# A change to a kernel

A Trainium2 kernel in Tile. Each change is traced through the code before it is run; then its result is given, and at the end why.

## The inputs

From the reference program:

~~~python
D_MODEL = 1024
BATCH = 1
SEQ = 256
DEPTH = 2
N_A_LAYERS = DEPTH // 2
N_B_LAYERS = DEPTH - N_A_LAYERS
MEM_TOKENS = 256
D_FF = 2816
HEAD_DIM = 64
MEM_HEADS = 4
MEM_WIDTH = MEM_HEADS * HEAD_DIM
MLSTM_HEADS = 4
MLSTM_HEAD_DIM = 192
MLSTM_WIDTH = MLSTM_HEADS * MLSTM_HEAD_DIM
MLSTM_CHUNK = 128
CONV_WIDTH = 4
DILATED_GROUPS = ((128, 1), (512, 4), (2048, 16))
HEADS_PER_GROUP = 4
N_DIL_HEADS = HEADS_PER_GROUP * len(DILATED_GROUPS)
DIL_WIDTH = N_DIL_HEADS * HEAD_DIM
A_IN_WIDTH = 4 * MLSTM_WIDTH + 2 * MLSTM_HEADS + MEM_WIDTH
B_IN_WIDTH = DIL_WIDTH + MEM_WIDTH
NUM_BUCKETS = 32
MAX_DISTANCE = 2048
RMS_EPS = 1e-6
NEG_INF = -1e30
ATTN_SCALE = HEAD_DIM ** -0.5
kernel_name = 'yoco_mlstm_dilated_macaron_hybrid'
_drawn_inputs = setup_inputs
def setup_inputs(seed: int = 0) -> dict:
    key = jax.random.key(seed)
    ks = iter(jax.random.split(key, 40))
    nrm = lambda shape, scale: jax.random.normal(next(ks), shape, jnp.float32) * scale
    gain = lambda shape: 1.0 + nrm(shape, 0.02)
    D, F = D_MODEL, D_FF
    return {
        'x': nrm((BATCH, SEQ, D), 1.0),
        'mem': nrm((BATCH, MEM_TOKENS, D), 1.0),
        'ffn1_norm': gain((DEPTH, D)),
        'ffn1_w_gate': nrm((DEPTH, D, F), D ** -0.5),
        'ffn1_w_up': nrm((DEPTH, D, F), D ** -0.5),
        'ffn1_w_down': nrm((DEPTH, F, D), F ** -0.5),
        'ffn2_norm': gain((DEPTH, D)),
        'ffn2_w_gate': nrm((DEPTH, D, F), D ** -0.5),
        'ffn2_w_up': nrm((DEPTH, D, F), D ** -0.5),
        'ffn2_w_down': nrm((DEPTH, F, D), F ** -0.5),
        'mix_norm': gain((DEPTH, D)),
        'mem_norm': gain((DEPTH, D)),
        'w_mem_kv': nrm((DEPTH, D, 2 * MEM_WIDTH), D ** -0.5),
        'mem_q_norm': gain((DEPTH, HEAD_DIM)),
        'mem_k_norm': gain((DEPTH, HEAD_DIM)),
        'a_w_in': nrm((N_A_LAYERS, D, A_IN_WIDTH), D ** -0.5),
        'a_conv': nrm((N_A_LAYERS, CONV_WIDTH, 2 * MLSTM_WIDTH), CONV_WIDTH ** -0.5),
        'a_gate_bias': jnp.concatenate([nrm((N_A_LAYERS, MLSTM_HEADS), 0.1),
                                        3.0 + nrm((N_A_LAYERS, MLSTM_HEADS), 0.5)], axis=-1),
        'a_h_norm': gain((N_A_LAYERS, MLSTM_HEADS, MLSTM_HEAD_DIM)),
        'a_w_out': nrm((N_A_LAYERS, MLSTM_WIDTH + MEM_WIDTH, D), (MLSTM_WIDTH + MEM_WIDTH) ** -0.5),
        'b_w_q': nrm((N_B_LAYERS, D, B_IN_WIDTH), D ** -0.5),
        'b_q_norm': gain((N_B_LAYERS, HEAD_DIM)),
        'b_w_out': nrm((N_B_LAYERS, DIL_WIDTH + MEM_WIDTH, D), (DIL_WIDTH + MEM_WIDTH) ** -0.5),
        'kv_norm': gain((D,)),
        'w_kv': nrm((D, 2 * DIL_WIDTH), D ** -0.5),
        'kv_k_norm': gain((HEAD_DIM,)),
        'rel_bias': nrm((NUM_BUCKETS, N_DIL_HEADS), 0.3),
    }
def setup_inputs(seed=0):
    import zlib
    import numpy as np
    out = dict(_drawn_inputs(seed))
    spreads = {}
    factors = {'ffn1_norm': 4.447,
     'ffn2_norm': 5.416,
     'mix_norm': 3.933,
     'mem_norm': 8.0,
     'mem_q_norm': 8.0,
     'mem_k_norm': 8.0,
     'a_h_norm': 6.461,
     'b_q_norm': 8.0,
     'kv_norm': 8.0,
     'kv_k_norm': 8.0,
     'rel_bias': 2.822}
    for name, (base, spread) in spreads.items():
        noise = np.random.default_rng([zlib.crc32(name.encode()), seed]).standard_normal(out[name].shape)
        drawn = base * np.exp(spread * noise) if base else spread * noise
        out[name] = __import__('jax').numpy.asarray(drawn.astype(out[name].dtype))
    for name, factor in factors.items():
        out[name] = (out[name] * factor).astype(out[name].dtype)
    return out
~~~

## The kernel

This version passes the check below. Parts that the changes do not touch are left out, as marked.

~~~python
from contextlib import ExitStack
import numpy as np
import concourse.bass as bass
import concourse.tile as tile
from concourse import mybir
F32 = mybir.dt.float32
F32R = mybir.dt.float32r
BF16 = mybir.dt.bfloat16
AF = mybir.ActivationFunctionType
ALU = mybir.AluOpType
AX = mybir.AxisListType
PSUM = bass.MemoryType.PSUM
DRAM = bass.MemoryType.DRAM
P = 128
D = 1024
NK = D // P
FF = 2816
FB = 256
NB = FF // FB
EPS = 1e-6
NEG = -1e30
DK = 192
MW = 768
GROUPS = ((128, 1), (512, 4), (2048, 16))
RING = 8
RAW = 6
AHEAD = 3
SLACK = 0.8
# ... lines 29 to 34 stand in the diff
MEMORY = {(0, 1, 4): 0, (1, 1, 4): 1}
TAIL = 3
A_ORDER = (6, 7, 0, 1, 2, 3, 4, 5)
B_ORDER = (0, 2, 4, 6, 7, 1, 3, 5)
def _stream():
    units = []
    def proj(key, name, index, cols, each):
        k = 0
        while k < NK:
            n = min(each, NK - k)
            width = n * sum(b - a for _, a, b in cols)
            units.append((key + (k,), (name, index, cols, k, n), width))
            k += n
    def rows(key, name, index, order):
        for c in order:
            units.append((key + (c,), (name, index, None, c, 1), D))
    def single(key, name, index, lo, hi, kper):
        proj(key, None, index, ((name, lo, hi),), kper)
    def memory(layer):
        for m in range(2):
            units.append((("memT", layer, m), ("memT", None, None, m, 1), D))
        single(("mkv", layer), "w_mem_kv", layer, 0, 512, 2)
    def ffn(layer, which):
        g, u, d = (f"ffn{which}_w_{s}" for s in ("gate", "up", "down"))
        def gu(b):
            lo, hi = b * FB, (b + 1) * FB
            proj(("gu", layer, which, b), None, layer, ((g, lo, hi), (u, lo, hi)), 2)
        def dn(b):
# ... lines 63 to 91 left out
def _pack(units, w):
    parts = []
    for _, src, _ in units:
        name, index, cols, k, n = src
        if cols is None or cols == "turned":
            a = w[name][index] if index is not None else w[name]
# ... lines 98 to 103 left out
        for cname, lo, hi in cols:
            a = w[cname][index] if index is not None else w[cname]
# ... lines 106 to 132 left out
class _Model:
# ... lines 134 to 139 left out
    TABLES = {AF.Silu: "silu", AF.Exp: "exp", AF.Ln: "ln", AF.Sigmoid: "sigmoid"}
    def __init__(self):
        self.clock = {"scalar": 0.6, "vector": 0.6, "gpsimd": 0.6, "tensor": 0.6, "sync": 1.6}
        self.marks = {}
        self.slots = {}
        self.banks = set()
        self.table = None
        self.latest = 0.0
        self.window, self.columns, self.fast = 0, 0.0, False
# ... lines 149 to 159 left out
    def ready(self, ap, write=False, engine=None):
        name, lo, hi = self.span(ap)
        base, marks = self.marks.get(name, (0.0, ()))
# ... lines 163 to 165 left out
    def lag(self, before, engine, written=True):
        if before == engine:
            return self.SAME[engine] if written else 0.0
        return self.CROSS.get((before, engine), 0.25)
# ... lines 170 to 176 left out
    def tile(self, key, bufs, t, bank=False):
        held = self.slots.setdefault(key, [])
        base = 0.0
        if len(held) >= bufs:
            old = held.pop(0)
            b, marks = self.marks.pop(old, (0.0, ()))
            base = max([b] + [m[2] + 0.2 for m in marks])
        held.append(t.tensor.name)
        if bank:
            self.banks.add(t.tensor.name)
        self.marks[t.tensor.name] = (base, [])
    def free(self, key, bufs):
        held = self.slots.get(key, [])
        if len(held) < bufs:
            return 0.0
        b, marks = self.marks.get(held[0], (0.0, ()))
# ... lines 193 to 215 left out
class _Engine:
    def __init__(self, model, name, engine):
        self.model, self.name, self.engine = model, name, engine
    def __getattr__(self, method):
        call, model, name = getattr(self.engine, method), self.model, self.name
        def traced(out, *args, **kw):
            call(out, *args, **kw)
            aps = [a for a in list(args) + list(kw.values()) if isinstance(a, bass.AP)]
            outs = [out] + [kw[k] for k in ("accum_out",) if k in kw]
            ins = [a for a in aps if a is not kw.get("accum_out")]
            n = out.free_size()
            if method == "dma_start" and name != "sync":
                model.run(name, 1.0 if name == "gpsimd" else 0.1, outs, ins, 2.5)
                return
            if name == "sync":
                model.run(name, max(n * out.partition_size() * 4 / 360e3, 0.06), outs, ins, 2.0)
                return
            fixed, each = model.COST[name]
            cost = fixed + each * n
            if method == "tensor_reduce":
                cost = fixed + each * ins[0].free_size()
            if name == "vector" and any(a.free_size() == 1 for a in ins):
                cost += 0.06
            if method == "reciprocal":
                cost = fixed + 8 * each * n
            if kw.get("accum_out") is not None or isinstance(kw.get("scale"), bass.AP):
                cost += 0.09
            if name == "gpsimd" and ALU.pow in args:
                cost = 0.4 + 0.07 * n
            for a in args if method == "activation" else ():
                table = model.TABLES.get(a) if isinstance(a, AF) else None
                if table is not None and table != model.table:
                    model.table = table
                    cost += 1.3
# ... lines 250 to 259 stand in the diff
class _Engines:
    def __init__(self, model, nc):
        for name in ("scalar", "vector", "gpsimd", "sync"):
            setattr(self, name, _Engine(model, name, getattr(nc, name)))
FREE = "free"
class _Chain:
    def __init__(self, steps, ready):
        self.steps, self.ready = steps, ready
        self.done, self.busy, self.free = False, False, False
class _Kernel:
    def __init__(self, tc, ctx, io, out, units):
        self.model = _Model()
        self.tc, self.nc, self.io, self.out = tc, _Engines(self.model, tc.nc), io, out
        self.pe = tc.nc.tensor
        self.units = units
        self.index = {u[0]: i for i, u in enumerate(units)}
        self.offset = []
        off = 0
        for _, src, width in units:
            self.offset.append(off)
            off += P * width
        self.tiles = {}
        self.next = 0
        self.used = [0] * len(units)
        self.freed = 0
        self.loaded = 0
        self.running = []
        self.raw = {}
        self.side = []
        self.nested = 0
        self.bank = 0
        self.holder = [None, None]
        def pool(name, bufs=1, **kw):
            return self.pool(ctx, name, bufs, **kw)
        self.const = pool("const")
        self.keep = pool("keep")
        self.rawp = pool("raw", RAW)
# ... lines 297 to 302 stand in the diff
        self.dram = pool("dram", space=DRAM)
        self.banks = {"tp": self.tp, "acc": self.acc}
# ... lines 305 to 311 stand in the diff
    def spawn(self, steps):
        c = _Chain(steps, self.now)
        self.side.append(c)
        return c
    def step(self, c):
        model = self.model
        outer, model.latest = model.latest, 0.0
        c.busy = True
        self.nested += 1
        try:
            delay = next(c.steps)
            if delay == FREE:
                c.free, delay = True, 0.0
            c.ready = max(model.latest, c.ready) + (delay or 0.0)
        except StopIteration:
            c.done = c.free = True
            self.side.remove(c)
        c.busy = False
        self.nested -= 1
        model.latest = max(outer, model.latest)
    def earliest(self):
        return min((c for c in self.side if not c.busy), key=lambda c: c.ready, default=None)
    def until(self, t):
        while True:
            c = self.earliest()
            w = self.unit_ready()
            if min(w, c.ready if c else 1e9) > max(t, self.now):
                return
            if c is None or w < c.ready:
# ... lines 341 to 345 left out
    def finish(self, *chains):
        for c in chains:
            while c is not None and not c.done:
                e = self.earliest() if not self.nested else c
                self.step(c if c.ready <= e.ready else e)
    def wait(self, *chains):
        for c in chains:
            while not c.done:
                self.model.latest = max(self.model.latest, c.ready + 0.01)
                yield
    def when(self, *aps):
        self.model.latest = max([self.model.latest] + [self.model.ready(a) for a in aps])
        yield
    def psum(self, pool, shape, name, reserved=False):
        p, waited = self.banks[pool], 0.0
        while True:
# ... lines 362 to 364 left out
            t = self.model.free((id(p), pool), p.bufs) - EARLY
# ... lines 366 to 368 left out
            self.model.latest = max(self.model.latest, t)
# ... lines 370 to 395 left out
    def emit_unit(self):
# ... lines 397 to 400 left out
        def steps(raw):
            if key[0] == "memT":
                raw3 = raw.rearrange("p (k t) -> p k t", k=NK)
                self.nc.gpsimd.tensor_tensor(
                    raw3, raw3, self.gains[7 + key[1]].unsqueeze(2).to_broadcast([P, NK, P]), ALU.mult)
# ... lines 406 to 425 left out
    def unit_ready(self):
# ... lines 427 to 432 left out
        model = self.model
        at = max(model.ready(self.raw[i][:, :self.units[i][2]]),
                 model.free((id(self.ring), "hi"), RING), model.free((id(self.ring), "lo"), RING))
        if i - self.freed < AHEAD:
            return at
        return max(at, model.clock["scalar"] - SLACK, model.clock["vector"] - SLACK)
    def get(self, *key):
        i = self.index[key]
        while self.next <= i:
            assert self.next < self.freed + RING, key
            self.emit_unit()
        hi, lo, chain = self.tiles[i]
        self.finish(chain)
        return hi, lo
# ... lines 447 to 453 left out
    def matmul(self, out, lhsT, rhs, start, stop):
# ... lines 455 to 457 left out
        self.model.product(columns, max(columns, 4 * lhsT.free_size()) if columns > n else n,
                           lhsT.partition_size(), [out], [lhsT, rhs])
    def transpose(self, out, in_, ident):
        self.pe.transpose(out, in_, ident)
        self.model.product(2 * P, 2 * P, P, [out], [in_])
# ... lines 463 to 472 left out
    def rpow(self, ss, n, scale):
        nc = self.nc
        e = self.small.tile([P, 16], F32, tag="rpe", name="rp_e")
        r = self.small.tile([P, 16], F32, tag="rpr", name="rp_r")
        nc.gpsimd.tensor_scalar(e[:, :n], ss, scale, EPS, ALU.mult, ALU.add)
        nc.gpsimd.tensor_tensor(r[:, :n], e[:, :n], self.mhalf[:, :n], ALU.pow)
        return r
    def rms(self, src, out, later=LATER):
# ... lines 481 to 483 left out
        ss = self.small.tile([P, 2], F32, tag="ss", name="ss")
# ... lines 485 to 490 left out
        nc.gpsimd.tensor_tensor(out, out, self.mhalf[:, 0:1], ALU.pow)
    def transposed(self, src, hi, lo, chunks, gain=None, kept=None, old=False):
# ... lines 493 to 500 left out
        if gain is None:
# ... lines 502 to 506 left out
            nc.scalar.activation(hi[:, c, :], ps[:, j, :], AF.Copy, scale=gain[:, c:c + 1])
            if j == 0:
                yield
        for j, c in enumerate(chunks):
            g = gain[:, c:c + 1]
            nc.vector.scalar_tensor_tensor(lo[:, c, :], ps[:, j, :], g, hi[:, c, :].bitcast(F32),
                                           ALU.mult, ALU.subtract)
        if kept is not None and not old:
            nc.scalar.copy(kept[:, chunks[0]:chunks[-1] + 1, :], ps)
        if not old:
            self.leave("tp")
    def xt_tiles(self, t):
        hi = self.keep.tile([P, NK, P], F32R, tag=f"xh{t}", name=f"xh{t}")
        lo = self.keep.tile([P, NK, P], F32R, tag=f"xl{t}", name=f"xl{t}")
        return hi, lo
    def norm(self, t, h, gain, later, keep, old):
        if h == 0:
            self.xT[t] = self.xt_tiles(t)
        else:
            yield from self.wait(self.normed[t][0])
        yield from self.when(self.x[t][:, h * 512:(h + 1) * 512])
        if later:
            yield later
        if keep and h == 0:
            self.kept[t] = self.work.tile([P, NK, P], F32, tag="mem", name="xr")
        yield from self.transposed(self.x[t], *self.xT[t], [4 * h + j for j in range(4)], gain,
                                   self.kept[t] if keep or old else None, old)
    def then(self, gain, old=False, keep=False, later=0.0):
        def after(t, h):
# ... lines 536 to 542 stand in the diff
        nc = self.nc
        sq = self.work.tile([P, 512], F32, tag="sq", name="sq")
        nc.scalar.activation(sq[:, :n * 64], src, AF.Square, scale=rstd)
        nc.vector.tensor_scalar(out, src, rstd, None, ALU.mult)
        yield FREE
        ss = self.small.tile([P, 8], F32, tag="hss", name="hss")
        nc.vector.tensor_reduce(ss[:, :n], sq[:, :n * 64].rearrange("p (h e) -> p h e", e=64),
                                AX.X, ALU.add)
        r = self.rpow(ss[:, :n], n, 1.0 / 64)
        yield 3.0
        o3 = out.rearrange("p (h e) -> p h e", e=64)
        nc.vector.tensor_tensor(o3, o3, r[:, :n].unsqueeze(2).to_broadcast([P, n, 64]), ALU.mult)
        yield
    def query_rms(self, src, n, q, out, rstd):
        nc = self.nc
        sq = self.work.tile([P, 512], F32, tag="sq", name="sq")
        nc.scalar.activation(sq[:, :n * 64], src, AF.Square, scale=rstd)
        nc.vector.tensor_scalar(q, src, rstd, None, ALU.mult)
        yield FREE
        ss = self.small.tile([P, 8], F32, tag="hss", name="hss")
        nc.vector.tensor_reduce(ss[:, :n], sq[:, :n * 64].rearrange("p (h e) -> p h e", e=64),
                                AX.X, ALU.add)
        nc.gpsimd.tensor_scalar(ss[:, :n], ss[:, :n], 64 * EPS, None, ALU.add)
        nc.gpsimd.tensor_tensor(out, ss[:, :n], self.mhalf[:, :n], ALU.pow)
    def memory_stats(self):
        for m in range(2):
            mt = self.work.tile([P, D], F32, tag="mem", name="mt")
            self.nc.sync.dma_start(mt, self.io["mem"][0, m * P:(m + 1) * P, :])
            self.mem_stats[m] = self.spawn(self.rms(mt, self.mem_rstd[m]))
    def bank_of(self, b, name="mkv"):
        if self.holder[b] is not None:
# ... lines 574 to 580 left out
    def project(self, ps, x, key, n, kper):
        for k in range(0, NK, kper):
# ... lines 583 to 585 left out
            wh, wl = self.get(*key, k)
            self.until(max(self.model.ready(a) for a in (wl, lo[:, k:min(k + kper, NK), :])))
# ... lines 588 to 593 left out
    def block(self, x, key, n, kper, after):
        b = self.bank
        self.bank = 1 - b
# ... lines 597 to 601 left out
    def opening(self, ps, key):
        nc = self.nc
        self.xT = [self.xt_tiles(t) for t in range(2)]
        gain = self.gains[0]
# ... lines 606 to 632 left out
        for t in range(2):
            self.stats[t] = self.spawn(self.rms(self.x[t], self.rstd[t], 3.0))
    def both(self, ps, key):
        for k in range(0, NK, 2):
            wh, wl = self.get(*key, k)
            self.until(self.model.ready(wl))
# ... lines 639 to 646 left out
    def ffn(self, layer, which, after, memory=None):
        with ExitStack() as ctx:
            self.ffn_in(layer, which, after, memory, self.pool(ctx, f"ffn{layer}{which}"))
    def ffn_in(self, layer, which, after, memory, fp):
        nc = self.nc
        acc, chains, hT, blocks, made = [], {}, {}, {}, {}
        def activated(ps, t, out):
            yield from self.wait(self.stats[t])
            rstd = self.rstd[t]
            sil = self.work.tile([P, FB], F32, tag="ta", bufs=4, name="sil")
            nc.scalar.activation(sil, ps[:, :FB], AF.Silu, scale=rstd)
            yield
            nc.vector.scalar_tensor_tensor(out, ps[:, FB:], rstd, sil, ALU.mult, ALU.mult)
# ... lines 660 to 707 left out
        def dn(b, t):
# ... lines 709 to 717 left out
            for n, (c, h) in enumerate(pairs):
                wh, wl = self.get("dn", layer, which, b, c)
                self.until(max(self.model.ready(a) for a in (wl, parts[c][1])))
# ... lines 721 to 757 left out
    def memory_kv(self, layer, pool):
# ... lines 759 to 763 left out
        def keys(m):
            def steps(ps):
                kn = self.work.tile([P, 512], F32, tag="kn", name="kn")
                yield from self.wait(self.mem_stats[m])
                rstd = self.mem_rstd[m]
                nc.scalar.activation(vm[:, m, :], ps[:, 256:], AF.Copy, scale=rstd)
                yield from self.head_norm(ps[:, :256], 4, kn[:, :256], rstd)
# ... lines 771 to 778 left out
        for k in range(0, NK, 2):
            for m in range(2):
                if k == 0:
                    ps.append(self.bank_of(m))
                    xT.append([a.rearrange("p (k t) -> p k t", k=NK)
                               for a in self.get("memT", layer, m)])
                hi, lo = xT[m]
                wh, wl = self.get("mkv", layer, k)
                self.until(self.model.ready(wl))
# ... lines 788 to 798 left out
    def memory_attn(self, qT, rq, mem, dst):
# ... lines 800 to 803 left out
        rq = rq.rearrange("p (c j) -> p j c", j=2)
# ... lines 805 to 811 left out
        for j, ps in enumerate(scores):
            nm = self.small.tile([P, 2], F32, tag="nm", name="nm")
            nc.vector.tensor_reduce(nm, ps, AX.X, ALU.max, negate=True)
            nc.vector.tensor_tensor(nm, nm, rq[:, j, :], ALU.mult)
            yield
            both = self.work.tile([P, 2, 512], F32, tag="mem", name="mp")
            p = both[:, 0, :].rearrange("p (c m) -> p c m", c=2)
            pT = both[:, 1, :].rearrange("p (b t) -> p b t", b=4)
            den = self.small.tile([P, 2], F32, tag="den", name="den")
            for c in range(2):
                nc.scalar.activation(p[:, c, :], ps[:, c, :], AF.Exp, bias=nm[:, c:c + 1],
                                     scale=rq[:, j, c:c + 1], accum_out=den[:, c:c + 1])
# ... lines 824 to 841 left out
                for j in range(2):
                    h = 2 * c + j
                    self.matmul(po[j * 64:(j + 1) * 64, c, :], vm[:, m, h * 64:(h + 1) * 64],
                                turned[j][1][:, 2 * c + m, :], m == 0, m == 1)
        yield
        yield from self.split(*dst(), po[:, :2, :])
        self.leave("acc")
    def out_part(self, key, t, acc, haT, order, chunks, after=None):
        nc = self.nc
        last = chunks[-1] == order[-1]
        pairs = [(c, h) for c in chunks for h in range(2)]
        if last:
            pairs = pairs[:-2 * TAIL] + [(c, h) for h in range(2) for c in chunks[-TAIL:]]
        for c, h in pairs:
            wh, wl = self.get(key, c)
            self.until(max(self.model.ready(a) for a in (wl, haT[c][1])))
            f = slice(h * 512, (h + 1) * 512)
            self.mm3(acc[h], haT[c], (wh[:, f], wl[:, f]),
                     c == order[0], c == order[-1])
            if c == order[-1]:
                nc.vector.tensor_tensor(self.x[t][:, f], acc[h], self.x[t][:, f], ALU.add)
            if h == 1:
                self.release(key, c)
            self.tick()
        if last:
            for h in range(2):
                after(t, h)
    def mixer_a(self, after):
# ... lines 870 to 900 stand in the diff
                    yield from self.wait(self.stats[t])
                    rstd = self.rstd[t]
                    nc.vector.scalar_tensor_tensor(g[:, t, :], ps[:, 256:264], rstd, gbias,
                                                   ALU.mult, ALU.add)
                    qn = self.work.tile([P, 512], F32, tag="kn", name="qn")
                    yield from self.query_rms(ps[:, :256], 4, qn[:, :256], rq[t], rstd)
                    yield
                    tp = yield from self.psum("tp", [P, 4, P], "tpq")
                    for c in range(2):
                        self.transpose(tp[:, c, :], qn[:, c * P:(c + 1) * P], self.ident)
                    yield
                    nc.scalar.activation(qmT[t], tp[:, :2, :], AF.Copy, scale=mq)
                    self.leave("tp")
                return steps
            def gates():
                f = g[:, :, 4:8]
                nc.vector.scalar_tensor_tensor(ab, f, -1.0, f, ALU.mult, ALU.max)
                nc.vector.tensor_scalar(nlf, f, -1.0, 0.0, ALU.mult, ALU.max)
                yield
                nc.scalar.activation(ab, ab, AF.Exp, scale=-1.0)
                nc.scalar.activation(ab, ab, AF.Ln, bias=1.0)
                yield
                nc.vector.tensor_tensor(nlf, nlf, ab, ALU.add)
                yield
                pu = yield from self.psum("acc", [P, 512], "pu")
                self.matmul(pu[0:4, 0:P], nlf[:, 0, :], self.tri, True, False)
                self.matmul(pu[0:4, 0:P], g[:, 0, 0:4], self.ident, False, True)
                self.matmul(pu[0:4, P:2 * P], nlf[:, 0, :], self.ones, True, False)
                self.matmul(pu[0:4, P:2 * P], nlf[:, 1, :], self.tri, False, False)
# ... lines 930 to 943 left out
                nc.vector.tensor_copy(uc, tpu[:, :16].rearrange("p (t c) -> p t c", t=2))
                self.leave("tp")
                nc.vector.tensor_tensor(em, uc[:, :, 0:4], g[:, :, 0:4], ALU.subtract)
                nc.vector.tensor_tensor(em, em, uc[:, :, 4:8], ALU.add)
                yield
                nc.scalar.activation(em, em, AF.Exp)
            def conv(pre, base, dst):
                yield from self.when(*pre)
                y = mp.tile([P, 3, 256], F32, tag="y", bufs=2, name="y")
                for c in range(3):
# ... lines 954 to 957 left out
                    w = convw[:, base + c, :]
# ... lines 959 to 967 left out
            def qk(name, base, dst, between=lambda t: None):
                pre = []
                def copy(t):
                    def steps(ps):
                        pr = self.work.tile([P, 384], F32, tag="ta", bufs=4, name="pre")
                        nc.scalar.activation(pr, ps[:, :384], AF.Copy, scale=self.rstd[t])
# ... lines 974 to 981 left out
            def vproj(pair):
                def copy(t):
                    def steps(ps):
                        nc.scalar.activation(vx[:, t, 2 * pair:2 * pair + 2, 0:DK],
                                             ps[:, :384].rearrange("p (h e) -> p h e", h=2),
                                             AF.Copy, scale=self.rstd[t])
# ... lines 988 to 992 left out
            def head(h, wait):
                pair, j = divmod(h, 2)
                yield from self.when(uc, ncb)
                e = self.work.tile([P, 384], F32, tag="hh", bufs=5, name="e")
                nc.vector.tensor_scalar(e[:, 0:256], ncb[:, h, :], uc[:, 0, h:h + 1], 0.0,
                                        ALU.add, ALU.min)
                nc.vector.tensor_scalar(e[:, 256:384], ncb[:, h, P:256], uc[:, 1, h:h + 1], 0.0,
# ... lines 1000 to 1019 left out
                nc.vector.scalar_tensor_tensor(w, ps[:, :384], DK ** -0.5, e, ALU.mult, ALU.mult)
# ... lines 1021 to 1023 left out
                pn3 = pn[:, :2 * (DK + 1)].rearrange("p (t e) -> p t e", t=2)
                self.matmul(pn3[:, 0, :], w[:, 0:P], vx[:, 0, h, :], True, True)
                self.matmul(pn3[:, 1, :], w[:, P:256], vx[:, 0, h, :], True, False)
                self.matmul(pn3[:, 1, :], w[:, 256:384], vx[:, 1, h, :], False, True)
                yield
                den = self.small.tile([P, 2], F32, tag="dn", name="dn")
                nd = self.small.tile([P, 2], F32, tag="dn2", name="nd")
                nc.vector.tensor_copy(den, pn3[:, :, DK])
                nc.vector.scalar_tensor_tensor(nd, den, -1.0, den, ALU.mult, ALU.max)
                nc.vector.tensor_tensor(nd, nd, em[:, :, h], ALU.max)
                nc.vector.reciprocal(nd, nd)
                hm = self.work.tile([P, 2, DK], F32, tag="hh", bufs=5, name="hm")
                nc.vector.tensor_tensor(hm, pn3[:, :, :DK],
                                        nd.unsqueeze(2).to_broadcast([P, 2, DK]), ALU.mult)
                self.leave("acc")
                yield
                ss = self.small.tile([P, 2], F32, tag="ss", name="ssh")
                for t in range(2):
                    junk = self.work.tile([P, 512], BF16, tag="junk", name="junk")
                    nc.scalar.activation(junk[:, :DK], hm[:, t, :], AF.Square,
                                         accum_out=ss[:, t:t + 1])
                r = self.rpow(ss, 2, 1.0 / DK)
                yield
                f = slice(h * DK, (h + 1) * DK)
# ... lines 1048 to 1052 left out
            def oproj(pair, wait, ts):
                def gated(t):
                    def steps(ps):
                        sg = self.work.tile([P, 384], F32, tag="ta", bufs=4, name="sg")
                        nc.scalar.activation(sg, ps[:, :384], AF.Sigmoid, scale=self.rstd[t])
# ... lines 1058 to 1070 left out
            def remember(t):
                yield from self.wait(*memory_chains[:t])
                yield from self.memory_attn([qmT[t][:, c, :] for c in range(2)], rq[t], mem,
# ... lines 1074 to 1082 left out
            for t in range(2):
                memory_chains.append(self.spawn(remember(t)))
            waits = [qk("q1", 3, qT[1]), qk("k1", 9, kT[1])]
            vproj(1)
            self.finish(*chains)
            chains1 = heads(1, waits)
            haT, haTt = [None, None], [None, None]
            gated0 = oproj(0, chains, [0, 1])
            first, rest = [], []
            for t in range(2):
                gated1 = oproj(1, chains1, [t])[0]
                tiles = self.xt_tiles(t)
                haT[t] = [tuple(a[:, c, :] for a in tiles) for c in range(6)] + \
                         [tuple(a[:, c, :] for a in haM[t]) for c in range(2)]
                haTt[t] = tiles
                first.append(self.spawn(turned(t, [([0, 1, 2], [gated0[t]])])))
                rest.append(self.spawn(turned(t, [([3, 4, 5], [first[t], gated1])])))
            acc = [[self.acc.tile([P, 512], F32, tag="acc", name=f"oacc{t}{h}") for h in range(2)]
                   for t in range(2)]
            for t in range(2):
                self.finish(memory_chains[t], first[t])
                self.out_part("ao", t, acc[t], haT[t], A_ORDER, A_ORDER[:5])
            for t in range(2):
                self.finish(rest[t])
                self.out_part("ao", t, acc[t], haT[t], A_ORDER, A_ORDER[5:], after)
    def shared_kv(self, again):
        nc, io = self.nc, self.io
        kp = self.shared
# ... lines 1111 to 1117 stand in the diff
            hot = self.work.tile([32, 384], F32, tag="ta", bufs=4, name="hot")
            nc.sync.dma_start(hot, io["consts"][0:32, 384:768])
            mask = self.work.tile([12, 384], F32, tag="ta", bufs=4, name="mask")
            nc.sync.dma_start(mask, io["consts"][0:12, 768:1152])
            yield 8.0
            pb = yield from self.psum("tp", [P, 512], "pb")
            self.matmul(pb[0:12, :384], rel, hot, True, True)
            rr = self.work.tile([12, 384], F32, tag="ta", bufs=4, name="rr")
            nc.vector.tensor_tensor(rr, pb[0:12, :384], mask, ALU.add)
            self.leave("tp")
            diag = self.dram.tile([12, 384], F32, name="diag")
            nc.sync.dma_start(diag, rr)
            nc.sync.dma_start(self.bias,
                              bass.AP(diag.tensor, diag.offset, [[1, P], [384, 12], [1, 256]]))
        def taken(b, t):
            nk = (8, 4, 0)[b]
            def steps(ps):
                yield from self.wait(self.stats[t])
                rstd = self.rstd[t]
                if nk < 8:
                    v0 = (0, 0, 256)[b]
                    nc.scalar.activation(self.v[:, t, v0:v0 + 512 - nk * 64], ps[:, nk * 64:],
                                         AF.Copy, scale=rstd)
                if nk:
                    kn = self.work.tile([P, 512], F32, tag="kn", name="kn")
                    yield from self.head_norm(ps[:, :nk * 64], nk, kn[:, :nk * 64], rstd)
                    tp = yield from self.psum("tp", [P, 4, P], "tpk")
                    for c in range(nk // 2):
                        self.transpose(tp[:, c, :], kn[:, c * P:(c + 1) * P], self.ident)
                    nc.scalar.activation(self.kT[:, 4 * b:4 * b + nk // 2, t * P:(t + 1) * P],
                                         tp[:, :nk // 2, :], AF.Copy, scale=kg)
                    self.leave("tp")
            return steps
        self.spawn(biases())
        for b in range(3):
            for t in range(2):
                self.block(t, ("kv", b), 512, 2, taken(b, t))
                if b == 2:
                    for h in range(2):
                        again(t, h)
    def mixer_b(self, after):
        nc, io = self.nc, self.io
        with ExitStack() as ctx:
# ... lines 1161 to 1167 stand in the diff
                    qn = self.work.tile([P, 512], F32, tag="kn", name="qn")
                    yield from self.wait(self.stats[t])
                    rstd = self.rstd[t]
                    yield from self.query_rms(ps, 8, qn, rq[t][:, 8 * b:8 * b + 8], rstd)
                    yield
                    tp = yield from self.psum("tp", [P, 4, P], "tpq")
                    for c in range(4):
                        self.transpose(tp[:, c, :], qn[:, c * P:(c + 1) * P], self.ident)
                    if b == 0:
                        nc.scalar.activation(qT[t][:, 0:4, :], tp, AF.Copy, scale=qg)
                    else:
                        nc.scalar.activation(qT[t][:, 4:6, :], tp[:, 0:2, :], AF.Copy, scale=qg)
                        nc.scalar.activation(qT[t][:, 6:8, :], tp[:, 2:4, :], AF.Copy, scale=mq)
                    self.leave("tp")
                return steps
            def score(t, p, queries, before, out):
                yield from self.wait(*queries, *before)
                yield from self.when(qT[t], rq[t])
                n = (t + 1) * P
                lanes = range(2 * p, 2 * p + 2)
                if t == 0:
                    banks = yield from self.psums(2, [P, 4, P], "pa")
                    ps = [[bank[:, g, :] for g in range(3)] for bank in banks]
                    tiles = [self.work.tile([P, 3, P], F32, tag="ta", bufs=4, name="s")
                             for _ in lanes]
                else:
                    banks = yield from self.psums(3, [P, 2, 256], "pa")
                    other = yield from self.psum("tp", [P, 2, 256], "pb")
                    ps = [[banks[0][:, 0, :], banks[0][:, 1, :], banks[2][:, 0, :]],
                          [banks[1][:, 0, :], banks[1][:, 1, :], other[:, 0, :]]]
                    tiles = [mp.tile([P, 3, 256], F32, tag="s", bufs=2, name="s") for _ in lanes]
# ... lines 1199 to 1204 left out
                for i, j in enumerate(lanes):
                    for g in range(3):
                        h = 4 * g + j
                        nc.vector.scalar_tensor_tensor(tiles[i][:, g, :], ps[i][g],
                                                       rq[t][:, h:h + 1], _rev(self.bias[:, h, :n]),
# ... lines 1210 to 1214 left out
            def attend(t, j, scored, tiles, pT):
# ... lines 1216 to 1218 left out
                nm = self.small.tile([P, 1], F32, tag="nmb", name="nmb")
                nc.vector.tensor_reduce(nm, s, AX.XY, ALU.max, negate=True)
                yield
                den = self.small.tile([P, 1], F32, tag="denb", name="denb")
# ... lines 1223 to 1252 left out
            def remember(t, queries, before):
                yield from self.wait(*queries, *before)
                yield from self.memory_attn([qT[t][:, 6 + c, :] for c in range(2)],
                                            rq[t][:, 12:16], self.mem,
                                            lambda: [a[:, 6:8, :] for a in haT[t]])
            lanes, pairs, memory = [[], []], [[], []], [None, None]
            def attention(t):
                queries = [self.block(t, ("bq", b), 512, 2, query(b, t)) for b in range(2)]
                haT[t] = self.xt_tiles(t)
                for p in range(2):
                    pT, tiles = [[], []], []
                    before = lanes[0][2 * p:2 * p + 2] + pairs[0][p:p + 1] if t else []
                    before += lanes[t][:2] if t and p else []
                    scored = self.spawn(score(t, p, queries, before, tiles))
                    for j in range(2):
                        lanes[t].append(self.spawn(attend(t, 2 * p + j, scored, tiles, pT[j])))
                    pairs[t].append(self.spawn(values(t, p, lanes[t][2 * p:], pT, [])))
                memory[t] = self.spawn(remember(t, queries, memory[:t]))
            def out(t, pool, tag):
                chunks = [tuple(a[:, c, :] for a in haT[t]) for c in range(NK)]
                acc = [pool.tile([P, 512], F32, tag=tag, name=f"oacc{t}{h}") for h in range(2)]
                self.finish(pairs[t][0])
                self.out_part("bo", t, acc, chunks, B_ORDER, B_ORDER[:3])
                self.finish(memory[t])
                self.out_part("bo", t, acc, chunks, B_ORDER, B_ORDER[3:5])
                self.finish(pairs[t][1])
                self.out_part("bo", t, acc, chunks, B_ORDER, B_ORDER[5:], after)
            attention(0)
            attention(1)
            self.finish(*self.holder)
            out(0, self.mm, "mm")
            out(1, self.mm, "mm")
    def run(self, stop=None):
# ... lines 1286 to 1301 stand in the diff
        self.xraw = [self.work.tile([P, 4, 2 * P], F32, tag="mem", name="xraw") for _ in range(2)]
        def load_xT(q):
            nc.sync.dma_start(self.xraw[q // 2][:, 2 * (q % 2):2 * (q % 2) + 2, :], io["xT"][q])
# ... lines 1305 to 1313 stand in the diff
            self.load_unit()
        self.load_unit()
        c = self.const.tile([P, 384], F32, name="consts")
        self.ident, self.tri, self.ones = (c[:, i * P:(i + 1) * P] for i in range(3))
        load_x(0)
        self.load_unit()
        load_x(1)
        nc.sync.dma_start(c, io["consts"][:, 0:3 * P])
        def store(t, h):
            f = slice(h * 512, (h + 1) * 512)
            nc.sync.dma_start(self.out[0, t * P:(t + 1) * P, f], self.x[t][:, f])
        then = self.then
        def memory(layer, pool):
            if layer == 0:
                self.memory_stats()
            self.mem = self.memory_kv(layer, pool)
        with ExitStack() as ctx:
            pool = self.pool(ctx, "memory")
            self.ffn(0, 1, store if stop == 1 else then(1), lambda: memory(0, pool))
            if stop == 1:
                return
            self.mixer_a(store if stop == 2 else then(2))
        if stop == 2:
            return
        with ExitStack() as ctx:
            self.shared = self.pool(ctx, "shared")
            self.ffn(0, 2, store if stop == 3 else then(3, keep=True))
            if stop == 3:
# ... lines 1342 to 1351 left out
def _arrays(inputs):
# ... lines 1353 to 1364 left out
    arrays["gains"] = np.concatenate([a.reshape(NK, P).T for a in norms] +
# ... lines 1366 to 1375 left out
def kernel(**inputs):
# ... lines 1377 to 1380 left out
    io = {k: nc.dram_tensor(f"in_{k}", a.shape, mybir.dt.from_np(a.dtype), kind="ExternalInput").ap()
# ... lines 1382 to 1387 left out
~~~

## The check

Each version is built for the chip and then run in the instruction-level simulator with its race detector on. The run must end, and the outputs must be finite and agree with the reference within bounds. A version can fail by a data race, a semaphore race, a deadlock, NaN or inf, wrong values, a read of memory that it has not written, or a refusal by the build. The simulator fills memory that was never written with NaN and refuses most reads of bytes that still belong to an earlier tile. Tile gives a tile its slot at its first write; tiles of one tag take their slots in the order in which the code first writes them, while other ready work may be reordered; a deadlock over slots is found when the kernel is built. The race detector takes semaphore waits and drains, with what follows from them, as order. Queue order serves between TensorE's matmuls and transposes, except in the row-tile case below; on another engine it does not order a compute instruction's write after an earlier compute instruction's read, whatever the distance. It also counts as data races, when nothing orders them, two engines on one PSUM bank and 32-partition quadrant, reads included; two matmuls from different row tiles of one tiling mode into one bank and quadrant; and two Pool instructions in which different Q7 cores both read or both write the same 16 partitions, the cores being counted from each operand's start partition. A wait on an engine's compute instruction covers its earlier compute instructions. Most reads of SBUF or PSUM bytes last written under another tensor's name are refused, padding included.

## Change 1, to the kernel above

~~~diff
--- before.py
+++ after.py
@@ -29,6 +29,7 @@
 LATER = 1.5
 EARLY = 0.0
 WARM = 9
+LINE = 512
 PAUSE = 1.0
 def turned(layer, which, b):
     return b < NB - 1 and ((layer, which) != (0, 1) or b > 1)
@@ -250,10 +251,13 @@
             model.run(name, cost, outs, ins)
         return traced
 class _Pool:
-    def __init__(self, model, pool, bufs, bank):
-        self.model, self.pool, self.bufs, self.bank = model, pool, bufs, bank
+    def __init__(self, model, pool, bufs, space):
+        self.model, self.pool, self.bufs = model, pool, bufs
+        self.bank, self.on_chip, self.begun = space == PSUM, space is None, False
     def tile(self, shape, dtype, tag=None, bufs=None, name=None):
         kw = {k: v for k, v in (("tag", tag), ("bufs", bufs)) if v is not None}
+        if self.on_chip and not self.begun:
+            kw["align_bytes"], self.begun = LINE, True
         t = self.pool.tile(shape, dtype, name=name, **kw)
         self.model.tile((id(self), tag or name), bufs or self.bufs, t[:], self.bank)
         return t
@@ -297,6 +301,7 @@
         self.ring = pool("ring", RING)
         self.work = pool("work", 2)
         self.small = pool("small", 8)
+        self.tiny = pool("tiny")
         self.mm = pool("mm", 2, space=PSUM)
         self.tp = pool("tp", 2, space=PSUM)
         self.acc = pool("acc", 4, space=PSUM)
@@ -305,7 +310,7 @@
         self.held = {"tp": 0, "acc": 0}
     def pool(self, ctx, name, bufs=1, **kw):
         p = ctx.enter_context(self.tc.tile_pool(name=name, bufs=bufs, **kw))
-        return _Pool(self.model, p, bufs, kw.get("space") == PSUM)
+        return _Pool(self.model, p, bufs, kw.get("space"))
     @property
     def now(self):
         return self.model.clock["tensor"]
@@ -536,7 +541,7 @@
             self.normed[t] = self.normed[t][:1] if h else []
             self.normed[t].append(self.spawn(self.norm(t, h, self.gains[gain], t * later, keep, old)))
             if h and not old:
-                self.rstd[t] = self.keep.tile([P, 1], F32, tag=f"rstd{t}", bufs=2, name="rstd")
+                self.rstd[t] = self.tiny.tile([P, 1], F32, tag=f"rstd{t}", bufs=2, name="rstd")
                 self.stats[t] = self.spawn(self.rms(self.x[t], self.rstd[t], LATER + later))
         return after
     def head_norm(self, src, n, out, rstd):
@@ -870,31 +875,32 @@
         nc, io = self.nc, self.io
         with ExitStack() as ctx:
             mp = self.pool(ctx, "ma")
-            convw = mp.tile([P, 12, 4], F32, name="convw")
+            convw = self.tiny.tile([P, 12, 4], F32, name="convw")
             nc.sync.dma_start(convw, io["conv"])
-            gbias = mp.tile([P, 8], F32, name="gbias")
+            gbias = self.tiny.tile([P, 8], F32, name="gbias")
             gb = io["a_gate_bias"][0]
             nc.sync.dma_start(gbias, bass.AP(gb.tensor, gb.offset, [[0, P], [1, 8]]))
             hgain = mp.tile([P, MW], F32, name="hgain")
             hg = io["a_h_norm"][0]
             nc.sync.dma_start(hgain, bass.AP(hg.tensor, hg.offset, [[0, P], [1, MW]]))
             mq, mem = self.mq[0], self.mem
-            vx = mp.tile([P, 2, 4, DK + 1], F32, name="vx")
+            vx = mp.tile([P, 13 * P], F32, name="vx")
+            vx = vx[:, :8 * (DK + 1)].rearrange("p (t h e) -> p t h e", t=2, h=4)
             nc.gpsimd.memset(vx[:, :, :, DK:DK + 1], 1.0)
             qT = [mp.tile([P, 3, 256], F32, name=f"qT{i}") for i in range(2)]
             kT = [mp.tile([P, 3, 256], F32, name=f"kT{i}") for i in range(2)]
             qmT = [mp.tile([P, 2, P], F32, name=f"qmT{t}") for t in range(2)]
-            rq = [mp.tile([P, 4], F32, name=f"rqa{t}") for t in range(2)]
+            rq = [self.tiny.tile([P, 4], F32, name=f"rqa{t}") for t in range(2)]
             haM = [[mp.tile([P, 2, P], F32R, name=f"ham{t}{i}") for i in range(2)]
                    for t in range(2)]
-            g = mp.tile([P, 2, 8], F32, name="g")
-            ab = mp.tile([P, 2, 4], F32, name="ab")
-            nlf = mp.tile([P, 2, 4], F32, name="nlf")
+            g = self.tiny.tile([P, 2, 8], F32, name="g")
+            ab = self.tiny.tile([P, 2, 4], F32, name="ab")
+            nlf = self.tiny.tile([P, 2, 4], F32, name="nlf")
             uT = mp.tile([4, 256], F32, name="uT")
             ncg = mp.tile([4, 256], F32, name="ncg")
             ncb = mp.tile([P, 4, 256], F32, name="ncb")
-            uc = mp.tile([P, 2, 8], F32, name="uc")
-            em = mp.tile([P, 2, 4], F32, name="em")
+            uc = self.tiny.tile([P, 2, 8], F32, name="uc")
+            em = self.tiny.tile([P, 2, 4], F32, name="em")
             ha = [mp.tile([P, MW], F32, name=f"ha{t}") for t in range(2)]
             def query(t):
                 def steps(ps):
@@ -1111,7 +1117,7 @@
         self.kT = kp.tile([P, 6, 256], F32, name="kTs")
         self.v = kp.tile([P, 2, MW], F32, name="vs")
         self.bias = kp.tile([P, 12, 256], F32, name="bias")
-        rel = kp.tile([32, 12], F32, name="rel")
+        rel = self.tiny.tile([32, 12], F32, name="rel")
         kg = self.kg
         def biases():
             nc.sync.dma_start(rel, io["rel_bias"])
@@ -1161,7 +1167,7 @@
             mp = self.pool(ctx, "mb")
             qg, mq = self.qg, self.mq[1]
             qT = [mp.tile([P, NK, P], F32, name=f"qTb{t}") for t in range(2)]
-            rq = [mp.tile([P, 16], F32, name=f"rqb{t}") for t in range(2)]
+            rq = [self.tiny.tile([P, 16], F32, name=f"rqb{t}") for t in range(2)]
             haT = [None, None]
             def query(b, t):
                 def steps(ps):
@@ -1286,16 +1292,16 @@
         nc, io = self.nc, self.io
         self.x, self.xT = [], [None, None]
         self.rstd, self.stats, self.normed = [None, None], [None, None], [[], []]
-        self.mem_rstd = [self.keep.tile([P, 1], F32, name=f"memr{m}") for m in range(2)]
+        self.mem_rstd = [self.tiny.tile([P, 1], F32, name=f"memr{m}") for m in range(2)]
         self.mem_stats, self.kept = [None, None], [None, None]
-        self.mhalf = self.const.tile([P, 16], F32, name="mhalf")
+        self.mhalf = self.tiny.tile([P, 16], F32, name="mhalf")
         nc.gpsimd.memset(self.mhalf, -0.5)
         warm = self.const.tile([P, 512], BF16, name="warm")
         nc.vector.memset(warm, 0.0)
         ps = self.tp.tile([P, 512], F32, tag="tp", name="warm")
         for _ in range(WARM):
             self.pe.matmul(ps, lhsT=warm[:, :P], rhs=warm, start=True, stop=True)
-        g = self.const.tile([P, 78], F32, name="gains")
+        g = self.tiny.tile([P, 78], F32, name="gains")
         self.gains = [g[:, i * NK:(i + 1) * NK] for i in range(9)]
         heads = [g[:, 72 + i:73 + i] for i in range(6)]
         self.mk, self.mq, self.kg, self.qg = heads[0:2], heads[2:4], heads[4], heads[5]
@@ -1305,9 +1311,9 @@
         def load_x(t):
             self.x.append(self.keep.tile([P, D], F32, name=f"x{t}"))
             nc.sync.dma_start(self.x[t], io["x"][0, t * P:(t + 1) * P, :])
-            self.rstd[t] = self.keep.tile([P, 1], F32, tag=f"rstd{t}", bufs=2, name="rstd")
+            self.rstd[t] = self.tiny.tile([P, 1], F32, tag=f"rstd{t}", bufs=2, name="rstd")
         nc.scalar.dma_start(g, io["gains"])
-        table = self.const.tile([P, 1], F32, name="table")
+        table = self.tiny.tile([P, 1], F32, name="table")
         nc.scalar.activation(table, self.mhalf[:, 0:1], AF.Silu)
         for q in range(4):
             load_xT(q)
~~~

### Trace

1. The hunks in order.
 - `LINE = 512` is a new module constant.
 - `_Pool.__init__` takes `space` instead of a boolean and derives `bank`, `on_chip` and `begun`. `_Pool.tile` adds `align_bytes=512` to the first tile of each pool whose space is None.
 - A pool `tiny` (bufs 1, SBUF) is opened after `small`. `pool()` passes `kw.get("space")` on.
 - `rstd{t}` (bufs=2) moves from `keep` to `tiny` in `then` and in `load_x`.
 - In `mixer_a`, `convw`, `gbias`, `rqa{t}`, `g`, `ab`, `nlf`, `uc` and `em` move from `ma` to `tiny`. `vx` becomes a [128, 1664] tile viewed through a slice and a rearrange.
 - `rel` leaves `shared`, and `rqb{t}` leaves `mb`.
 - `memr{m}` leaves `keep`, and `mhalf`, `gains` and `table` leave `const`.

2. The constructor. The old last argument was `kw.get("space") == PSUM`, and the new code computes `self.bank = space == PSUM`. For `mm`, `tp` and `acc` the space is PSUM, so bank is True and on_chip is False. For `dram` the space is DRAM, so bank is False and `space is None` is False. For the rest, `kw` has no space, so None gives bank False and on_chip True. PSUM and DRAM tiles therefore never get the new keyword. `p.bufs` in `psum` still finds `self.bufs`. The one printed construction of `_Pool` is in `pool()`, and it is updated.

3. The first-tile keyword. Trip one in `ring`: begun is False, so kw gains `align_bytes` and begun becomes True. Trip two adds nothing. `LINE, True` unpacks onto two targets correctly. In `work` the first tile is the `xraw` tile of tag "mem" or whichever comes first; later tiles of that tag come without the keyword. Could a tag with mixed alignment requests be refused, or could the builder not know the keyword? No printed line shows the signature, and the Trainium skill does not say whether mixed requests in one tag are refused. The verdict cannot rest on that. Stricter alignment changes addresses, and 512 is a multiple of every element size here, so the operand start rule of the Trainium skill's SBUF page holds.

4. Does `self.tiny` exist before each use? It is assigned in `__init__` beside `small`. All uses are in `run`, `then`, `mixer_a`, `mixer_b` and `shared_kv`, which take an already built object. Its context is `ctx`, the kernel-wide one, so it outlives `ma`, `mb` and `shared`.

5. Could two tiles in `tiny` share a one-slot tag? The names are memr0, memr1, mhalf, gains, rstd0, rstd1, table, convw, gbias, rqa0, rqa1, g, ab, nlf, uc, em, rel, rqb0 and rqb1. The `g` of `run` is named "gains", while the `g` of `mixer_a` is named "g", so they are distinct. If `mixer_a` ran twice, `convw` would need its slot back, but N_A_LAYERS is 1 and `run` prints one call. `mixer_b` and `shared_kv` correspond to the single B layer; their call lines are left out. Each single-buffered tag is then drawn once, and no slot wait arises.

6. The `rstd` rotation. The tag `rstd0` with bufs=2 is drawn first in `load_x` and again in `then`. Both sites now name `self.tiny`. Had one stayed in `keep`, the ring would have split harmlessly; as printed, the sequence of slots 0, 1, 0, 1 is unchanged. A third draw waits for readers of the first, the statistic of two stages earlier, as before. The model key uses `id(self)` of the pool, one object for both sites, so the recorded waits are the same and the emission order does not shift.

7. Writers before readers of the moved tiles. `mhalf` is written by `nc.gpsimd.memset(self.mhalf, -0.5)` directly after the call and read by `table`'s activation. `gains` is loaded by `nc.scalar.dma_start(g, io["gains"])`. `convw` and `gbias` are loaded by the unchanged sync DMAs. `rel` is loaded in `biases()` before the matmul. `rqa{t}` is written through `query_rms(..., rq[t], rstd)`. `ab` and `nlf` are written in `gates`. `g` is written per `t` in the query steps. Only pool objects changed, and the same handles flow on.

8. `vx`. The tile is 13*128 = 1664 fp32. The slice is 8*(192+1) = 1544, which is within 1664. The rearrange `(t h e)` with t=2 and h=4 gives e = 193, so strides are 772, 193 and 1. The memset hits e=192 for eight (t, h) pairs. `vproj` writes `vx[:, t, 2*pair:2*pair+2, 0:DK]` for pair 0 and 1, thus heads 0..3. Reads are `vx[:, 0, h, :]` and `vx[:, 1, h, :]`, 193 columns each; the last is h=3, t=1, elements 1351..1543. Does anything read columns 1544..1663, which nobody writes? In the printed lines, every use passes through the rebound four-dimensional view, so the tail stays unread. The rebinding happens before any closure captures `vx`, and closures see the final binding. The partition dimension stays dim 0 with the tile's row step, now 1664, and is legal for the Pool memset, ScalarE and TensorE.

9. The matmul outputs `pn3[:, 0, :]` and their start flags are untouched, so PSUM accumulation is as before.

10. Space. Growth first: `vx` gains 6656 - 6176 = 480 bytes. The `ma` tiles that left total 192+32+32+32+64+32+32+64+32 = 512 bytes with 32-byte padding, and they are now resident always; `rel` adds 64 and `rqb` adds 128. Alignment adds at most 511 at the base of each SBUF pool. Many pools become whole multiples of 512 once the small tiles are gone: `const` holds 1536 + 1024 = 2560, `keep` holds 4096-byte tiles, and `raw` and `ring` hold 4096-byte tiles. So the gaps fall mainly after `small` and `tiny`. Net growth in any phase is about 1 to 2 KiB.

11. The total in `mixer_a`, for what prints: const 2560, keep 24576, raw 6*4096 = 24576, ring 16*4096 = 65536, work about 32256, small about 3 KiB, `tiny` about 1.3 KiB, and `ma` about 46 KiB with `y` in two buffers. That comes near 197 to 200 KiB before the memory pool, against about 208 KiB. The memory pool's tiles, part of `conv` and `head`, and the FFN pool are left out, so the total cannot be formed. This is the one live risk, though growth is small.

12. Races. Moving tiles alters which bytes neighbour which, not who accesses them. Tile derives dependencies from the tiles themselves, and no instruction is added or removed. Persistent small tiles remove some reuse of bytes between `ma`, `mb` and the FFN pools, so fewer bytes change owner.

13. Weighing. No certain fault was found. The riskiest new access is the `vx` view, closed by `vx[:, :8 * (DK + 1)].rearrange(...)` matching the 1544 elements written by the memset and `vproj`. The possible failure ranked first is a build refusal, for space or for the alignment keyword; wrong values or stale reads come well behind. The forecast is that this version passes.

Verdict before the run: it passes the check (chance of passing: 84 in 100).

### Result

The version was refused by the build.

~~~text
AssertionError: In a pool, same tags must have the same bufs, align_bytes and offset, but bufs 2 != 2 or align_bytes 32 != 512 or offset None != None for mem
  line 1391, in kernel: _program(tc, units, io, out)
  line 1381, in _program: _Kernel(tc, ctx, io, out, units).run(stop)
  line 1308, in run: self.xraw = [self.work.tile([P, 4, 2 * P], F32, tag="mem", name="xraw") for _ in range(2)]
  line 261, in tile: t = self.pool.tile(shape, dtype, name=name, **kw)
~~~

## Trying a fix

Step 3 asks whether mixed alignment in one tag is refused, but leaves it open. The message says yes: for tag "mem", one `xraw` tile asks for `align_bytes` 512 and the other for the default 32; bufs 2 and offset None agree. The first draw from `work` sets `begun` in the changed `_Pool.tile`, so the second loses the keyword. The same slip awaits `ring` (tag "hi") and any other pool whose first tag is drawn again. A repair must give every tile of the first tag the same request. The wrapper serves all pools, so it belongs there. In `small`, aligning eight slots of a few bytes could cost up to 512 bytes each, so a pool that opens with under 128 elements per partition keeps 32.

~~~diff
--- before.py
+++ after.py
@@ -254,9 +254,14 @@
     def __init__(self, model, pool, bufs, space):
         self.model, self.pool, self.bufs = model, pool, bufs
-        self.bank, self.on_chip, self.begun = space == PSUM, space is None, False
+        self.bank, self.on_chip = space == PSUM, space is None
+        self.begun, self.lined = False, None
     def tile(self, shape, dtype, tag=None, bufs=None, name=None):
         kw = {k: v for k, v in (("tag", tag), ("bufs", bufs)) if v is not None}
         if self.on_chip and not self.begun:
-            kw["align_bytes"], self.begun = LINE, True
+            self.begun = True
+            if int(np.prod(shape[1:])) >= P:
+                self.lined = tag or name
+        if self.lined is not None and (tag or name) == self.lined:
+            kw["align_bytes"] = LINE
         t = self.pool.tile(shape, dtype, name=name, **kw)
         self.model.tile((id(self), tag or name), bufs or self.bufs, t[:], self.bank)
~~~

The choice is made once per pool and remembered by tag, so both `xraw` tiles and all later "mem" tiles ask for 512, as do repeated draws of "hi" in `ring` and the draws in `raw`. PSUM and DRAM pools still get nothing. The "mem" slots of 4096 bytes need no padding between them, and `small` and `tiny` stay packed. Space remains the main risk: the printed tiles in `mixer_a` come near 200 KiB with the memory pool's left-out tiles still to add. Chance of passing: 83 in 100.

The patched version was refused by the build.

~~~text
ValueError: Not enough space for pool "ma" with 45.96875 kb per partition, max_allocated=0 in MemoryType.SB. There was 43.25 kb per partition left
  Pool allocated at kernel.py:317
  line 1396, in kernel: _program(tc, units, io, out)
  line 1384, in _program: with ExitStack() as ctx:
~~~

### A second try, on top of the first

The tag refusal is gone; a lack of space that it hid now shows. Pool "ma" wants 45.96875 kb, 47072 bytes, against 43.25 kb, 44288 bytes: 2784 too few. Its printed tiles sum to 46592, and the other 480 is `LINE` less 32, most likely the reserve for one aligned tile. Five pools before `small` (`const`, `keep`, `raw`, `ring`, `work`) and "memory" likely reserve as much each. `tiny` adds 704 bytes net. The trigger is the request in every `_Pool.tile`. By their printed tiles the first five hold whole lines, so if the first starts on a line, only what follows `small` and `tiny` needs a request. A repair can drop the superfluous reserves, keeping one for "memory" and one for "shared". Letting `warm` take a "junk" slot of the same shape frees 1024 bytes more.

~~~diff
--- before.py
+++ after.py
@@ -255,5 +255,5 @@
         self.model, self.pool, self.bufs = model, pool, bufs
         self.bank, self.on_chip = space == PSUM, space is None
-        self.begun, self.lined = False, None
+        self.begun, self.lined = True, None
     def tile(self, shape, dtype, tag=None, bufs=None, name=None):
         kw = {k: v for k, v in (("tag", tag), ("bufs", bufs)) if v is not None}
@@ -1302,5 +1302,5 @@
         self.mhalf = self.tiny.tile([P, 16], F32, name="mhalf")
         nc.gpsimd.memset(self.mhalf, -0.5)
-        warm = self.const.tile([P, 512], BF16, name="warm")
+        warm = self.work.tile([P, 512], BF16, tag="junk", name="warm")
         nc.vector.memset(warm, 0.0)
         ps = self.tp.tile([P, 512], F32, tag="tp", name="warm")
@@ -1341,4 +1341,5 @@
         with ExitStack() as ctx:
             pool = self.pool(ctx, "memory")
+            pool.begun = False
             self.ffn(0, 1, store if stop == 1 else then(1), lambda: memory(0, pool))
             if stop == 1:
@@ -1349,4 +1350,5 @@
         with ExitStack() as ctx:
             self.shared = self.pool(ctx, "shared")
+            self.shared.begun = False
             self.ffn(0, 2, store if stop == 3 else then(3, keep=True))
             if stop == 3:
~~~

Five reserves of 480 and the 1024 bytes of `warm` leave about 47712 bytes, and "ma" without its own reserve wants 46592. From `shared` on, growth over the original is about 96 bytes, and 32 less than the original once `mb` opens, so those phases should fit too. New risks are a later "junk" draw waiting for the warming matmuls, which Tile orders, and left-out tiles in the late phases. If reserves are counted per slot, more space comes back. Chance of passing: 79 in 100.

The patched version passed the check.

The run confirms that the patched version builds and fits; it was not run on a chip. The patch cures both refusals. It does so partly by withdrawing most of the alignment requests that the change added: requests stay only for "memory" and "shared", so `ma`, `mb`, the FFN pools and the five early pools have no requested line start and rely on position. No run read a start address or tested the `warm` move alone. "every `_Pool.tile`" is false: only tiles with "`(tag or name) == self.lined`" asked. The whole-line claim guesses at the left-out `raw` and `ring` draws.

## Why change 1 failed

The deciding rule is in the first message: in one pool, draws of one tag must agree in bufs, align_bytes and offset. `begun` belonged to the pool, while the request has to hold for the tag. Before the change no printed draw passed an alignment, so the draws of a tag could not differ in it.

The second fault has a rule of its own: a pool is refused when its bytes per partition exceed what the pools open before it have left. Alignment is paid for out of the same space. The printed tiles of `ma` leave exactly `LINE` less 32 of its reported size unexplained, which makes one reserve per aligned tile likely; how the allocator counts it is not printed. The starting kernel fitted with small tiles inside `ma`. The change kept those resident in `tiny` and asked for alignment in pool after pool. Dropping the requests in the early pools and in `ma`, and moving `warm`, made room. The move alone frees only 1024 of the 2784 missing bytes, so it could not have sufficed.

On a chip. The build refuses this version, so no program exists and nothing reaches a chip.

The trace in hindsight. Step 3 held the first fault and let it go. It noted that in `work` "later tiles of that tag come without the keyword", asked "Could a tag with mixed alignment requests be refused", and then set the question aside because no signature is printed. That a stricter alignment is harmless to operands does not answer it. The `xraw` list comprehension draws tag "mem" twice in a row, and the flag belongs to the pool while slots belong to a tag. Step 13 named the alignment keyword as a possible refusal but still forecast a pass.

Step 11 put space forward as "the one live risk". The build stopped the failing version earlier, but the first try's run then showed that risk to be real. Step 10's 480 and 512 bytes recount correctly; its "about 1 to 2 KiB" is too low. The starting kernel fitted, and the version of the first try fell 2784 bytes short at `ma`, so growth there was at least that much. Step 10 counted gaps only where a base would be off a line, while the size reported for `ma` has room for 480 bytes beyond its printed tiles.

To carry over. When a wrapper adds an allocation keyword on a condition kept per pool, list the draws of each tag and check that every one passes the same bufs, align_bytes and offset. A flag that fires only on a pool's first draw breaks the tag of that draw if the tag is drawn again. Then count what each alignment request may reserve against the space left.
